# A change to a kernel

A Trainium2 kernel in raw Bass. Each change is traced through the code before it is run; then its result is given, and at the end why.

## The inputs

From the reference program:

~~~python
D_MODEL = 1024
BATCH = 1
SEQ = 256
DEPTH = 2
CONV_WIDTH = D_MODEL // 2
CONV_GROUPS = 8
CONV_K = 3
HEAD_DIM = 64
ATT_WIDTH = D_MODEL - CONV_WIDTH
ATT_HEADS = ATT_WIDTH // HEAD_DIM
IN_WIDTH = 3 * CONV_WIDTH + 3 * ATT_WIDTH
MOBA_BLOCK = 256
MOBA_TOPK = 3
QUERY_CHUNK = 32
ROPE_THETA = 10000.0
N_GROUPS = 4
EXPERTS_PER_GROUP = 4
N_EXPERTS = N_GROUPS * EXPERTS_PER_GROUP
TOP_K_IN_GROUP = 2
D_FF_EXPERT = D_MODEL // 4
EPS = 1e-6
NEG = -1e30
kernel_name = "hymba_conv_moba_hmoe_adaln"
_drawn_inputs = setup_inputs
def setup_inputs(seed: int = 0) -> dict:
    key = jax.random.key(seed)
    ks = jax.random.split(key, 24)
    f32 = jnp.float32
    D, L = D_MODEL, DEPTH
    def nrm(k, shape, s):
        return jax.random.normal(k, shape, f32) * s
    x = jax.random.normal(ks[0], (BATCH, SEQ, D), f32)
    c = jax.random.normal(ks[1], (BATCH, D), f32)
    offset = jax.random.randint(ks[2], (BATCH, 1), 0, 4096, dtype=jnp.int32)
    positions = offset + jnp.arange(SEQ, dtype=jnp.int32)[None, :]
    return {
        "x": x,
        "c": c,
        "positions": positions,
        "norm1_g": 1.0 + nrm(ks[3], (L, D), 0.02),
        "norm2_g": 1.0 + nrm(ks[4], (L, D), 0.02),
        "w_ada": nrm(ks[5], (L, D, 6 * D), 0.5 * D ** -0.5),
        "b_ada": nrm(ks[6], (L, 6 * D), 0.02),
        "w_in": nrm(ks[7], (L, D, IN_WIDTH), D ** -0.5),
        "conv_w": nrm(ks[8], (L, CONV_K, CONV_WIDTH), CONV_K ** -0.5),
        "q_norm_g": 1.0 + nrm(ks[9], (L, HEAD_DIM), 0.02),
        "k_norm_g": 1.0 + nrm(ks[10], (L, HEAD_DIM), 0.02),
        "conv_out_g": 1.0 + nrm(ks[11], (L, CONV_WIDTH), 0.02),
        "attn_out_g": 1.0 + nrm(ks[12], (L, ATT_WIDTH), 0.02),
        "w_out": nrm(ks[13], (L, D, D), D ** -0.5),
        "w_router_group": nrm(ks[14], (L, D, N_GROUPS), D ** -0.5),
        "b_router_group": nrm(ks[15], (L, N_GROUPS), 0.01),
        "w_router_expert": nrm(ks[16], (L, D, N_EXPERTS), D ** -0.5),
        "b_router_expert": nrm(ks[17], (L, N_EXPERTS), 0.01),
        "w_gate": nrm(ks[18], (L, N_EXPERTS, D, D_FF_EXPERT), D ** -0.5),
        "w_up": nrm(ks[19], (L, N_EXPERTS, D, D_FF_EXPERT), D ** -0.5),
        "w_down": nrm(ks[20], (L, N_EXPERTS, D_FF_EXPERT, D), D_FF_EXPERT ** -0.5),
    }
def setup_inputs(seed=0):
    import zlib
    import numpy as np
    out = dict(_drawn_inputs(seed))
    spreads = {}
    factors = {'norm1_g': 4.453,
     'norm2_g': 4.272,
     'q_norm_g': 8.0,
     'k_norm_g': 8.0,
     'conv_out_g': 6.026,
     'attn_out_g': 6.671,
     'b_router_group': 6.695,
     'b_router_expert': 8.0}
    for name, (base, spread) in spreads.items():
        noise = np.random.default_rng([zlib.crc32(name.encode()), seed]).standard_normal(out[name].shape)
        drawn = base * np.exp(spread * noise) if base else spread * noise
        out[name] = __import__('jax').numpy.asarray(drawn.astype(out[name].dtype))
    for name, factor in factors.items():
        out[name] = (out[name] * factor).astype(out[name].dtype)
    return out
~~~

## The kernel

This version passes the check below. Parts that the changes do not touch are left out, as marked.

~~~python
from contextlib import ExitStack
import concourse.bass as bass
import numpy as np
from concourse import mybir
ALU = mybir.AluOpType
ACT = mybir.ActivationFunctionType
AX = mybir.AxisListType
F32 = mybir.dt.float32
F32R = mybir.dt.float32r
I32 = mybir.dt.int32
P = 128
EPS = 1e-6
# ... lines 13 to 22 left out
SLOTS = 64
PAIR_BANK = (0, 4, 2, 0)
PASSES = ((0, 0), (0, 1), (1, 0))
def trunk(nc, x, c, positions, norm1_g, norm2_g, w_ada, b_ada, w_in, conv_w, q_norm_g, k_norm_g,
          conv_out_g, attn_out_g, w_out, w_rg, b_rg, w_re, b_re, w_gate, w_up, w_down, out):
    _, S, D = x.shape
    L = norm1_g.shape[0]
    CW = conv_out_g.shape[1]
    AW = attn_out_g.shape[1]
    HD = q_norm_g.shape[1]
    H = AW // HD
    NE, _, F = w_gate.shape[1:]
    NG = w_rg.shape[2]
    EG = NE // NG
    NR = NG + NE
    T = S // P
    KD = D // P
# ... lines 40 to 43 left out
    NP = NE // 2
# ... lines 45 to 55 left out
    with ExitStack() as ctx:
        def sb(name, shape, dt=F32):
            return ctx.enter_context(nc.sbuf_tensor(name, shape, dt))
        def sem(name):
            return ctx.enter_context(nc.semaphore(name))
        ps = ctx.enter_context(nc.psum_tensor("ps", [P, 8, 512], F32))
# ... lines 62 to 64 left out
        mod_rows = sb("mod_rows", [P, 512])
        gates = sb("gates", [P, 2, D])
# ... lines 67 to 70 left out
        qkT = sb("qkT", [P, 2, H // 2, S])
# ... lines 72 to 76 left out
        wflat = work[:, :, :, :].rearrange("p a b c -> p (a b c)")
        hf = wflat[:, 0:KD * S].rearrange("p (k s) -> p k s", k=KD)
        slots_i = wflat[:, 1024:1024 + P].bitcast(I32)
        ang = wflat[:, 512:512 + 3 * T * HH].rearrange("p (a t d) -> p a t d", a=3, t=T)
        ident = sb("ident", [P, P])
        ones = sb("ones", [P, P])
        rowsel = sb("rowsel", [P, 4])
# ... lines 84 to 86 left out
        c_rep = sb("c_rep", [P, KD, 32])
        g_qk = sb("g_qk", [P, L, 2, HD])
        mix_col = sb("mix_col", [P, KC, 5 * L])
# ... lines 90 to 96 stand in the diff
        invf = sb("invf", [P, HH])
# ... lines 98 to 101 left out
        before = sb("before", [P, P])
        slots = sb("slots", [P, P])
        tri = sb("tri", [P, EG, EG])
# ... lines 105 to 110 stand in the diff
        oh1 = sb("oh1", [P, T, NE])
        oh2 = sb("oh2", [P, T, NE])
        pick = sb("pick", [P, 2, T, NE])
# ... lines 114 to 119 stand in the diff
        xn_hi = act_hi[:, :, :].rearrange("p k s -> p (k s)").rearrange("p (t d) -> p t d", t=T)
        xn_lo = act_lo[:, :, :].rearrange("p k s -> p (k s)").rearrange("p (t d) -> p t d", t=T)
        hg = (qkT[:, :, :, :].rearrange("p w c s -> p (w c) s"),
              cbc[:, :, :, :].rearrange("p a c s -> p (a c) s"))
        sel = whi[:, 0:2, :]
        selT = wlo[:, 0:2, :].rearrange("p a (b s) -> p (a b) s", s=P)
        y_hi, y_lo = whi[:, 2, :], wlo[:, 2, :]
        y_f = v_sb[:, :, :].rearrange("p t d -> p (t d)")
# ... lines 128 to 144 stand in the diff
        unit_used = sem("unit_used")
# ... lines 146 to 148 left out
        ada_used = sem("ada_used")
        mod_evac = sem("mod_evac")
        mod_sum = sem("mod_sum")
        mod_read = sem("mod_read")
        mod_ready = sem("mod_ready")
# ... lines 154 to 188 left out
        row_added = sem("row_added")
# ... lines 190 to 195 stand in the diff
        count_done = sem("count_done")
# ... lines 197 to 199 left out
        comb_ready = sem("comb_ready")
# ... lines 201 to 227 left out
        res_ready = sem("res_ready")
        act_step = sem("act_step")
        dve_step = sem("dve_step")
        pool_step = sem("pool_step")
        X_LOADS = 16 * 5 * NE
        chunks = [("A0", 0), ("A1", 0)]
# ... lines 234 to 248 stand in the diff
            stream += [("w", l, u) for u in range(12, 16)]
            stream += [("a", chunk_of[("M", l)], k) for k in range(KD)]
# ... lines 251 to 262 left out
        for unit in stream:
# ... lines 264 to 266 left out
            counts[r] += 32 if unit[0] == "g" or unit[0] == "a" and unit[1] < 2 else 16
            ring_slot[unit], landed[unit] = r, counts[r]
            pos += 1
        block = ctx.enter_context(nc.Block())
        NPAR = 4 + 4 * L
        NLINES = 6
        @block.sync
        def _(sp):
            def load(unit):
                kind, l, i = unit
                r = ring_slot[unit]
                dst = raw[:, r, :]
                if kind == "a":
                    which, layer = chunks[l]
                    row = ada_v[layer, :, i, :]
                    if which in ("A0", "A1"):
                        c0 = 512 * int(which == "A1")
                        for j in range(2):
                            sp.dma_start(dst.rearrange("p (j v n) -> p j v n", j=2, v=2)[:, j, :, :],
                                         ada_v[layer, :, 2 * i + j, 0:2 * D].rearrange("p (v n) -> p v n", v=2)
                                         [:, :, c0:c0 + 512]).then_inc(raw_full[r], 16)
                        return
                    if which == "G":
                        src = row.rearrange("p (g n) -> p g n", g=2)[:, :, 2 * D:3 * D]
                        dst = dst.rearrange("p (g n) -> p g n", g=2)
                    else:
                        src = row[:, 0:2 * D] if which == "A" else row[:, 3 * D:5 * D]
                    sp.dma_start(dst, src).then_inc(raw_full[r], 16)
                elif kind == "w" and i < 12:
                    blk, half = in_unit(i)
                    sp.dma_start(dst.rearrange("p (k n) -> p k n", k=4),
                                 win_v[l, :, 4 * half:4 * half + 4, blk * 512:(blk + 1) * 512]
                                 ).then_inc(raw_full[r], 16)
                elif kind == "w":
                    s, half = (i - 12) // 2, i % 2
                    sp.dma_start(dst.rearrange("p (k n) -> p k n", k=2),
                                 wout_v[l, s, :, 2 * half:2 * half + 2, :]).then_inc(raw_full[r], 16)
                elif kind == "g":
                    e, h = i
                    parts = dst.rearrange("p (g k f) -> p g k f", g=2, k=4)
                    for g, w in enumerate((gate_v, up_v)):
                        sp.dma_start(parts[:, g, :, :], w[l, e, h]).then_inc(raw_full[r], 16)
                else:
                    sp.dma_start(dst.rearrange("p (k n) -> p k n", k=2), down_v[l, i]
                                 ).then_inc(raw_full[r], 16)
            def wait_free(unit):
                kind, l, i = unit
# ... lines 314 to 321 left out
            def extra_loads(l):
                sp.wait_ge(over_known, l + 1)
                with sp.If(sp.value_load(over_i[0:1, l:l + 1], min_val=0, max_val=1) > 0):
                    sp.wait_ge(gu_used, 2 * NP * (l + 1))
                    for e in range(NE):
                        for part in range(3):
                            sp.wait_ge(x_used, 3 * NE * l + 3 * e + part)
                            if part < 2:
                                dst = stage.rearrange("p (g k f) -> p g k f", g=2, k=4)
# ... lines 331 to 352 left out
        def _(pool):
# ... lines 354 to 359 left out
            pool.memset(ident[:, :], 0.0).then_inc(pool_step, 1)
            pool.memset(ones[:, :], 1.0)
            pool.wait_ge(pool_step, 1)
            pool.affine_select(out=ident[:, :], in_=ident[:, :], compare_op=ALU.not_equal, fill=1.0,
                               base=0, pattern=[[-1, P]], channel_multiplier=1).then_inc(const_ready, 1)
            pool.memset(mask[:, :], 0.0).then_inc(pool_step, 1)
            pool.memset(before[:, :], 0.0).then_inc(pool_step, 1)
            pool.memset(tri[:, :, :], 0.0).then_inc(pool_step, 1)
            pool.wait_ge(pool_step, 4)
# ... lines 369 to 374 stand in the diff
            for a in (0, 256):
                last = pool.affine_select(out=mask[:, a:a + P], in_=mask[:, a:a + P], compare_op=ALU.is_ge,
                                          fill=NEG, base=0, pattern=[[-1, P]], channel_multiplier=1)
# ... lines 378 to 392 stand in the diff
            def link(ins):
                steps[0] += 1
                ins.then_inc(act_step, 1)
                act.wait_ge(act_step, steps[0])
            def lines(dst, src):
                act.dma_start(dst, src).then_inc(lines_in, 16)
# ... lines 399 to 405 left out
            def split_half(l, i):
                n = HALVES * l + i
                unit = ("w", l, i // 2)
                r = ring_slot[unit]
                act.wait_ge(raw_full[r], landed[unit])
                if n >= RING:
                    act.wait_ge(unit_used, n - RING + 1)
                if l > 0 and i < RING and slot(n) < 3:
                    act.wait_ge(scatter_done, NP * l)
                act.activation(whi[:, slot(n), :], raw[:, r, (i % 2) * 1024:(i % 2 + 1) * 1024], ACT.Copy
                               ).then_inc(hi_done, 1)
            def split(l, u):
                split_half(l, 2 * u)
                split_half(l, 2 * u + 1)
            def ada_out(kind, l):
                q = chunk_of[(kind, l)]
# ... lines 422 to 435 stand in the diff
                               bias=eps_col).then_inc(rstd_root, 1)
            def norm_evac(m, banks):
                act.wait_ge(mod_ready, m + 2 if m > 0 else 1)
# ... lines 439 to 455 left out
            for bank in (2, 3):
                act.wait_ge(xT_done, bank + 1)
                ins = act.activation(hf[:, 2 * bank:2 * bank + 2, :],
# ... lines 459 to 466 stand in the diff
            act.wait_ge(mod_ready, 2)
# ... lines 468 to 473 left out
            for l in range(L):
                n0 = HALVES * l
                m = 2 * l
                if l > 0:
                    for t in range(T):
                        root(m, t)
# ... lines 480 to 486 stand in the diff
                    bank = (4, 0)[w]
# ... lines 488 to 507 left out
                split(l, 10)
                split(l, 11)
# ... lines 510 to 515 stand in the diff
                    act.activation(qkT[:, w, :, :],
                                   ps[:, bank:bank + 2, :].rearrange("p a (b s) -> p (a b) s", s=S),
# ... lines 518 to 535 left out
                split(l, 13)
# ... lines 537 to 543 stand in the diff
                pT_out(3)
# ... lines 545 to 644 left out
        def _(dve):
            steps = [0]
            def link(ins):
                steps[0] += 1
                ins.then_inc(dve_step, 1)
                dve.wait_ge(dve_step, steps[0])
# ... lines 651 to 655 left out
            def split_half(l, i):
                n = HALVES * l + i
                dve.wait_ge(hi_done, n + 1)
                dve.tensor_tensor(wlo[:, slot(n), :],
                                  raw[:, ring_slot[("w", l, i // 2)], (i % 2) * 1024:(i % 2 + 1) * 1024],
                                  whi[:, slot(n), :].bitcast(F32), ALU.subtract).then_inc(lo_done, 1)
            def split(l, u):
                split_half(l, 2 * u)
                split_half(l, 2 * u + 1)
# ... lines 665 to 668 left out
            def token_scale(m, t):
                dve.wait_ge(rstd_root, T * m + t + 1)
                link(dve.reciprocal(stat[:, t:t + 1], stat[:, 2 + t:3 + t]))
                dst, src = tokmaj[:, t, :], res[:, t, :]
                if m % 2:
                    dst = dst.rearrange("p (h k q) -> p h q k", h=2, k=4)
# ... lines 675 to 703 left out
            for t in range(T):
# ... lines 705 to 710 stand in the diff
            dve.tensor_copy(mod_col[:, :, :, :],
                            ps[:, 4, 0:16 * L * KD].rearrange("p (h k r) -> p h k r", h=2, k=KD))
            link(dve.tensor_copy(mix_col[:, :, :], ps[:, 4, 16 * L * KD:16 * L * KD + 5 * L * KC]
                                 .rearrange("p (j r) -> p j r", j=KC)))
            def first_modulation(a):
                dve.wait_ge(mod_sum, a + 1)
                ks = slice(4 * a, 4 * a + 4)
                dve.tensor_tensor(mod_t[:, 0, :, ks], ps[:, 7, 0:8].rearrange("p (j v) -> p v j", v=2),
                                  mod_col[:, 0, ks, 0:2].rearrange("p j v -> p v j"), ALU.add).then_inc(mod_read, 1)
                dve.wait_ge(mod_read, a + 1)
                dve.scalar_tensor_tensor(out=mod_t[:, 0, 1, ks], in0=mod_t[:, 0, 1, ks], scalar=1.0,
                                         in1=mod_col[:, 0, ks, 6 * L], op0=ALU.add, op1=ALU.mult
                                         ).then_inc(mod_ready, 1)
            def modulation(kind, l):
                h = 0 if kind == "A" else 1
                step = steps_before[chunk_of[(kind, l)]]
                dve.wait_ge(mod_sum, step + 1)
                dve.tensor_tensor(mod_t[:, h, :, :].rearrange("p v (a j) -> p v a j", a=2),
                                  ps[:, 7, 0:16].rearrange("p (j v a) -> p v a j", j=4, v=2),
                                  mod_col[:, h, :, 6 * l + 3 * h:6 * l + 3 * h + 2]
                                  .rearrange("p (a j) v -> p v a j", a=2), ALU.add).then_inc(mod_read, 1)
                dve.wait_ge(mod_read, step + 1)
# ... lines 733 to 743 stand in the diff
                    js = slice(2 * bank, 2 * bank + 2)
                    link(dve.tensor_copy(act_hi[:, js, :], hf[:, js, :]))
# ... lines 746 to 753 stand in the diff
            for l in range(L):
# ... lines 755 to 758 left out
                if l > 0:
                    activation_parts(l, range(4))
# ... lines 761 to 767 stand in the diff
                        for half in range(2):
                            hs = slice(half * HH, half * HH + HH)
# ... lines 770 to 787 left out
                for t in range(T):
# ... lines 789 to 791 left out
                    parts = [wflat[:, s * 1024:(s + 1) * 1024] for s in range(2)]
# ... lines 793 to 813 left out
                def softmax_max(u):
                    dve.wait_ge(scores_done, 4 * l + u + 1)
                    b0 = PAIR_BANK[u]
                    rows = work[:, u // 2, 2 * (u % 2):2 * (u % 2) + 2, :]
# ... lines 818 to 843 left out
                for j in range(KC):
# ... lines 845 to 848 left out
                    for k in (1, 2):
                        link(dve.scalar_tensor_tensor(out=cc[:, j, :], in0=cg[:, j, k:k + S], scalar=taps[k],
                                                      in1=cc[:, j, :], op0=ALU.mult, op1=ALU.add))
# ... lines 852 to 861 stand in the diff
                    ins = dve.scalar_tensor_tensor(out=cc[:, j, :], in0=cc[:, j, :],
# ... lines 863 to 866 left out
                dve.tensor_tensor(act_lo[:, 0:KC, :], cc, act_hi[:, 0:KC, :].bitcast(F32),
                                  ALU.subtract).then_inc(ymc_ready, 1)
# ... lines 869 to 885 left out
                dve.tensor_tensor(act_lo[:, KC:KD, :], hf[:, KC:KD, :], act_hi[:, KC:KD, :].bitcast(F32),
                                  ALU.subtract).then_inc(yma_ready, 1)
                def residual(t, n):
                    cols = slice(n * 512, (n + 1) * 512)
                    link(dve.tensor_tensor(tokmaj[:, t, cols], ps[:, 2 * t + n, :], gates[:, 0, cols], ALU.mult))
# ... lines 891 to 896 stand in the diff
                dve.wait_ge(row_done, 2 * l + 2)
# ... lines 898 to 904 left out
                dve.tensor_tensor(stat[:, 1:2], stat[:, 60:61], stat[:, 61:62], ALU.add).then_inc(rstd_sum, 1)
                dve.wait_ge(rstd_root, T * m + 2)
                dve.reciprocal(stat[:, 1:2], stat[:, 3:4]).then_inc(rstd_ready, 1)
                dve.wait_ge(mod_ready, m + 2)
# ... lines 909 to 915 left out
                for t in range(T):
                    dve.wait_ge(xhi_ready, T * l + t + 1)
                    dve.tensor_tensor(xn_lo[:, t, :], tokmaj[:, t, :], xn_hi[:, t, :].bitcast(F32),
                                      ALU.subtract).then_inc(xlo_ready, 1)
                def wide(ap, n):
# ... lines 921 to 928 stand in the diff
                own = fives.unsqueeze(3).to_broadcast([P, T * (NG + 1), EG, EG])
# ... lines 930 to 964 left out
                dve.tensor_tensor(stat[:, 36:38], col(54), col(52), ALU.subtract).then_inc(rexp_in, 1)
# ... lines 966 to 970 left out
                dve.tensor_copy(over_i[:, l:l + 1], over[:, NE:NE + 1]).then_inc(over_known, 1)
# ... lines 972 to 974 left out
                link(dve.tensor_tensor(col(60), col(60), col(58), ALU.mult))
                link(dve.reciprocal(col(60), col(60)))
# ... lines 977 to 987 stand in the diff
                        dve.wait_ge(down_used, 2 * (NP * l + p) + n + 1)
                        if p > 0:
                            dve.wait_ge(ylo_ready, 2 * (NP * l + p - 1) + n + 1)
# ... lines 991 to 993 left out
                    for n in range(2):
                        dve.wait_ge(yhi_ready, 2 * (NP * l + p) + n + 1)
                        cols = slice(n * 512, (n + 1) * 512)
                        dve.tensor_tensor(y_lo[:, cols], y_f[:, cols], y_hi[:, cols].bitcast(F32), ALU.subtract
                                          ).then_inc(ylo_ready, 1)
# ... lines 999 to 1006 stand in the diff
                y_parts(NP - 1)
# ... lines 1008 to 1010 left out
                dve.wait_ge(scatter_done, NP * (l + 1))
                for t in range(T):
                    row = res[:, t, :].rearrange("p (a b) -> p a b", a=2)
                    dve.tensor_tensor(row, row, ps[:, 4 + 2 * t:6 + 2 * t, :], ALU.add).then_inc(moe_added, 1)
# ... lines 1015 to 1032 left out
                with dve.Else():
                    dve.sem_inc(x_step, x_steps[0] // (l + 1))
                    dve.sem_inc(x_hid, NE)
                    dve.sem_inc(x_added, T)
                dve.drain().then_inc(res_ready, 1)
                if l + 1 < L:
                    dve.wait_ge(res_ready, l + 1)
                    for t in range(T):
                        square_sum(t, slice(0, D), stat[:, t:t + 1]).then_inc(rstd_sum, 1)
        @block.tensor
        def _(pe):
# ... lines 1044 to 1051 stand in the diff
                    for i in range(4):
                        row = 2 * k + i // 2 if q < 2 else k
                        ins = pe.matmul(ps[32 * i:32 * i + 32, 6, :], c_rep[:, row, :],
                                        raw[:, ring_slot[unit], i * 512:(i + 1) * 512],
                                        start=(k == 0), stop=(k == chunk_units[q] - 1), skip_group_check=True)
                    ins.then_inc(ada_used, 1)
            def first_cols(a):
                pe.wait_ge(mod_evac, a + 1)
                if a > 0:
                    pe.wait_ge(mod_read, a)
                for j in range(4):
                    ins = pe.matmul(ps[:, 7, 2 * j:2 * j + 2], mod_rows[:, j * P:(j + 1) * P], rowsel2[:, :],
                                    start=True, stop=True)
# ... lines 1065 to 1085 stand in the diff
                    pe.wait_ge(xn_ready[t], m + 1)
# ... lines 1087 to 1093 left out
            def wait_half(l, i):
                n = HALVES * l + i
                pe.wait_ge(lo_done, n + 1)
# ... lines 1097 to 1103 stand in the diff
                for k in range(KD):
                    rows = mod_lines[:, k * P:(k + 1) * P] if h == 0 else mod_lines[:, (k // 4) * 512 + k % 4:
                                                                                  (k // 4 + 1) * 512:4]
                    c0 = 8 * L * (KD * h + k)
                    pe.transpose(ps[:, 4, c0:c0 + 8 * L], rows, ident[0:8 * L, 0:8 * L])
            for j in range(KC):
                c0 = 16 * L * KD + 5 * L * j
# ... lines 1111 to 1116 stand in the diff
            for l in range(L):
# ... lines 1118 to 1120 left out
                for u in range(6):
# ... lines 1122 to 1127 left out
                    for half in range(2):
                        w = wait_half(l, 2 * u + half)
                        if i == 0:
                            pe.wait_ge(act_ready, 4 * l + 2 * part + half + 1)
                        elif i == 1 and part == 0 and half == 0:
                            pe.wait_ge(act_ready, 4 * l + 2)
                        for kk in range(2):
                            k = 4 * part + 2 * half + kk
                            for t in range(T):
                                for p, (pa, pw) in enumerate(PASSES):
                                    ins = pe.matmul(ps[:, bank + t, :], acts[pa][:, k, t * P:(t + 1) * P],
# ... lines 1139 to 1151 stand in the diff
                        for kk in range(2):
                            k = 2 * half + kk
# ... lines 1154 to 1182 left out
                def scores(u):
                    for h, bank, _ in heads(u):
                        rows = slice((h % 2) * HD, (h % 2) * HD + HD)
# ... lines 1186 to 1215 left out
                ada_acc("G", l, range(4, 8))
# ... lines 1217 to 1227 stand in the diff
                for j in range(KC):
                    ins = pe.matmul(ps[:, 4, 0:S], ones[:, :], cb[:, j, :], start=(j == 0), stop=(j == KC - 1))
# ... lines 1230 to 1232 left out
                def out_half(s, half, t, ns):
                    w = wait_half(l, 24 + 4 * s + half)
# ... lines 1235 to 1261 left out
                for half in range(4):
                    out_half(1, half, 1, (1,)).then_inc(unit_used, 1)
                m = 2 * l + 1
                if l + 1 < L:
                    ada_acc("A", l + 1, range(0, 4))
                pe.wait_ge(row_added, 4 * l + 4)
# ... lines 1268 to 1282 stand in the diff
                pe.wait_ge(asg_ready, l + 1)
                pe.matmul(ps[:, 5, 0:T * NE], before[:, :], asg[:, :, :].rearrange("p t e -> p (t e)"), start=True,
                          stop=False, skip_group_check=True)
                pe.matmul(ps[:, 5, NE:2 * NE], ones[:, :], asg[:, 0, :], start=False, stop=True,
                          skip_group_check=True).then_inc(place_done, 1)
# ... lines 1288 to 1306 left out
                def gate_up(p, h):
# ... lines 1308 to 1315 left out
                    for kk in range(4):
# ... lines 1317 to 1319 left out
                        for i in range(2):
                            c0 = (p % 2) * P + i * SLOTS
                            ins = pe.matmul(ps[i * SLOTS:(i + 1) * SLOTS, 0, :], hg[p // 2 % 2][:, k, c0:c0 + SLOTS],
                                            ws[i][:, :, kk, :], start=(k == 0), stop=(k == KD - 1),
                                            skip_group_check=True)
                    ins.then_inc(gu_used, 1)
                def hid_transpose(p):
# ... lines 1327 to 1333 stand in the diff
                    pe.wait_ge(hidT_ready, E + 1)
# ... lines 1335 to 1339 left out
                    for n in range(2):
                        if p > 0:
                            pe.wait_ge(yg_ready, 2 * (E - 1) + n + 1)
                        for kk in range(2):
                            for i in range(2):
                                c0 = kk * D + n * 512
# ... lines 1346 to 1370 left out
                if l + 1 < L:
                    pe.wait_ge(mod_ready, m + 3)
# ... lines 1373 to 1379 left out
                        ins.then_inc(selT_done, 1)
# ... lines 1381 to 1388 stand in the diff
                    if p > 0:
# ... lines 1390 to 1404 left out
                with pe.If(pe.value_load(over_i[0:1, l:l + 1], min_val=0, max_val=1) > 0):
                    pe.wait_ge(yg_ready, 2 * NP * (l + 1))
                    for k in range(KD):
                        for t in range(T):
                            c0 = (k % 2) * S + t * P
# ... lines 1410 to 1461 left out
~~~

## The check

Each version is built for the chip and then run in the instruction-level simulator with its race detector on. The run must end, and the outputs must be finite and agree with the reference within bounds. A version can fail by a data race, a semaphore race, a deadlock, NaN or inf, wrong values, a read of memory that it has not written, or a refusal by the build. The simulator fills memory that was never written with NaN and refuses most reads of bytes that still belong to an earlier tile.

## Change 1, to the kernel above

~~~diff
--- before.py
+++ after.py
@@ -90,7 +90,8 @@
         mod_col = sb("mod_col", [P, 2, KD, 8 * L])
         mix_rows = cc.rearrange("p k s -> p (k s)")[0:5 * L, 0:CW]
         mod_lines = cb.rearrange("p k s -> p (k s)")[0:8 * L, 0:D]
-        r_w = sb("r_w", [P, L, KD, NR])
+        r_w = sb("r_w", [P, L, KD, 32])
+        r_sum = sb("r_sum", [P, NR])
         r_b = sb("r_b", [P, L, NR])
         pos_i = sb("pos_i", [P, T], I32)
         pos_f = sb("pos_f", [P, T])
@@ -105,6 +106,7 @@
         lg = sb("lg", [P, T, NR])
         beat = wflat[:, 2048:2208].rearrange("p (g a b) -> p g a b", a=EG, b=EG)
         tie = wflat[:, 2208:2368].rearrange("p (g a b) -> p g a b", a=EG, b=EG)
+        logit4 = wflat[:, 2368:2368 + S]
         rnk = sb("rnk", [P, T, NR])
         goh = sb("goh", [P, T, NG])
         asg = sb("asg", [P, T, NE])
@@ -114,6 +116,7 @@
         slot_of = sb("slot_of", [P, T, NE])
         gexp = sb("gexp", [P, T, NG])
         combine = sb("combine", [P, T, NE])
+        comb_parts = sb("comb_parts", [P, T, NP, 2, 2], F32R)
         cw = sb("cw", [P, NP])
         over = sb("over", [P, NE + 1])
         over_i = sb("over_i", [P, L], I32)
@@ -128,17 +131,25 @@
         sil = wflat[:, 0:2 * F].rearrange("p (b f) -> p b f", b=2)
         hid = wflat[:, 2 * F:4 * F].rearrange("p (b f) -> p b f", b=2)
         hidT = wflat[:, 1024:1536].rearrange("p (b k s) -> p b k s", b=2, k=2)
+        r_land = qkT[:, :, :, :].rearrange("p w c s -> p (w c s)")
+        rg_in = r_land[:, 0:64].rearrange("p (l h n) -> p l h n", l=L, h=2)
+        re_in = r_land[:, 64:320].rearrange("p (l h n) -> p l h n", l=L, h=2)
         stage = qkT[:, :, :, :].rearrange("p w c s -> p (w c s)")
         hfx = hg[1]
         hidT_x = wflat[:, 1536:2048].rearrange("p (t k s) -> p t k s", t=2, k=2)
+        gate_line = nc.dram_tensor("gate_line", [L, 4, 512], F32).ap()
         c_landed = sem("c_landed")
         x_landed = sem("x_landed")
         pos_in = sem("pos_in")
         par_in = sem("par_in")
+        rw_ready = sem("rw_ready")
         lines_in = sem("lines_in")
         lines_T = sem("lines_T")
         raw_full = [sem(f"raw_full{r}") for r in range(RAW)]
         gate_bias = sem("gate_bias")
+        gate_row_ready = sem("gate_row_ready")
+        gate_out = sem("gate_out")
+        gate_full = sem("gate_full")
         out_done = sem("out_done")
         hi_done = sem("hi_done")
         lo_done = sem("lo_done")
@@ -190,6 +201,9 @@
         yT_done = sem("yT_done")
         yf_ready = sem("yf_ready")
         yma_ready = sem("yma_ready")
+        rows_done = sem("rows_done")
+        rows_ready = sem("rows_ready")
+        rsum_ready = sem("rsum_ready")
         logit_done = sem("logit_done")
         asg_ready = sem("asg_ready")
         place_done = sem("place_done")
@@ -234,15 +248,15 @@
         for l in range(L):
             chunks += [("G", l), ("M", l)] + ([("A", l + 1)] if l + 1 < L else [])
         chunk_of = {q: i for i, q in enumerate(chunks)}
-        steps_before = [sum(2 if kind == "G" else 1 for kind, _ in chunks[:i]) for i in range(len(chunks))]
+        steps_before = [sum(1 for kind, _ in chunks[:i] if kind != "G") for i in range(len(chunks))]
         chunk_units = [4 if kind in ("A0", "A1") else KD for kind, _ in chunks]
         units_before = [sum(chunk_units[:i]) for i in range(len(chunks) + 1)]
         def in_unit(u):
             return (IN_ORDER[u % 3], u // 3) if u < 6 else (IN_ORDER[u // 2], u % 2)
         def slot(n):
             return (n + 1) % RING
-        stream = [("a", 0, k) for k in range(4)] + [("w", 0, u) for u in range(3)]
-        stream += [("a", 1, k) for k in range(4)]
+        stream = [("a", 0, k) for k in range(4)] + [("w", 0, 0), ("w", 0, 1)]
+        stream += [("a", 1, 0), ("a", 1, 1), ("w", 0, 2), ("a", 1, 2), ("a", 1, 3)]
         for l in range(L):
             stream += [("w", l, u) for u in range(3 if l == 0 else 2, 12)]
             stream += [("a", chunk_of[("G", l)], k) for k in range(KD)]
@@ -369,6 +383,7 @@
             for i in range(1, EG):
                 pool.memset(tri[:, i, 0:i], 1.0)
             pool.memset(cg[:, :, 0:2], 0.0)
+            pool.memset(r_w[:, :, :, :], 0.0).then_inc(pool_step, 1)
             pool.affine_select(out=before[:, :], in_=before[:, :], compare_op=ALU.is_ge, fill=1.0,
                                base=0, pattern=[[-1, P]], channel_multiplier=1).then_inc(const_ready, 1)
             pool.iota(slots_i, pattern=[[1, P]], base=0, channel_multiplier=0).then_inc(const_ready, 1)
@@ -378,15 +393,36 @@
             last.then_inc(const_ready, 1)
             def load(dst, src):
                 pool.dma_start(dst, src).then_inc(par_in, 16)
+            pool.wait_ge(ada_used, units_before[1])
             load(g_qk[:, :, 0, :], q_norm_g.partition_broadcast(P))
             load(g_qk[:, :, 1, :], k_norm_g.partition_broadcast(P))
+            pool.wait_ge(mod_ready, 2)
             load(r_b[:, :, 0:NG], b_rg.partition_broadcast(P))
             load(r_b[:, :, NG:NR], b_re.partition_broadcast(P))
+            pool.wait_ge(pool_step, 5)
             for l in range(L):
-                for w, c0, c1 in ((w_rg, 0, NG), (w_re, NG, NR)):
-                    rows = w[l].rearrange("(h p k) n -> h p k n", h=2, k=4)
+                for w, dst in ((w_rg, rg_in), (w_re, re_in)):
+                    rows = w[l].rearrange("(h p k) n -> h p (k n)", h=2, k=4)
                     for h in range(2):
-                        load(r_w[:, l, 4 * h:4 * h + 4, c0:c1], rows[h])
+                        load(dst[:, l, h, :], rows[h])
+            pool.wait_ge(par_in, 16 * NPAR)
+            pool.tensor_copy(r_w[:, :, :, 0:NG], rg_in.rearrange("p l h (k n) -> p l (h k) n", k=4))
+            pool.tensor_copy(r_w[:, :, :, NG:NR], re_in.rearrange("p l h (k n) -> p l (h k) n", k=4)
+                             ).then_inc(rw_ready, 1)
+            for l in range(L):
+                pool.wait_ge(mod_sum, steps_before[chunk_of[("G", l)]])
+                for g in range(2):
+                    c0 = (3 * g + 2) * D
+                    pool.dma_start(mod_rows[64 * g:64 * g + 33:32, :],
+                                   b_ada[l, c0:c0 + D].rearrange("(h n) -> h n", h=2)).then_inc(gate_bias, 16)
+                pool.wait_ge(gate_row_ready, l + 1)
+                pool.dma_start(gate_line[l], mod_rows[0:97:32, :]).then_inc(gate_out, 16)
+                pool.wait_ge(gate_out, 16 * (l + 1))
+                if l > 0:
+                    pool.wait_ge(res_ready, l)
+                pool.dma_start(gates[:, :, :].rearrange("p g n -> p (g n)"),
+                               gate_line[l].rearrange("r n -> (r n)").partition_broadcast(P)
+                               ).then_inc(gate_full, 16)
         @block.scalar
         def _(act):
             steps = [0]
@@ -422,14 +458,9 @@
                 act.wait_ge(ada_used, units_before[q + 1])
                 if q > 0:
                     act.wait_ge(mod_sum, steps_before[q])
+                if kind == "M":
+                    act.wait_ge(gate_full, 16 * (l + 1))
                 act.activation(mod_rows[:, :], ps[:, 6, :], ACT.Copy).then_inc(mod_evac, 1)
-            def gate_biases(l):
-                if l > 0:
-                    act.wait_ge(res_ready, l)
-                for h in range(2):
-                    c0 = (3 * h + 2) * D
-                    act.dma_start(gates[:, h, :], b_ada[l, c0:c0 + D].partition_broadcast(P)
-                                  ).then_inc(gate_bias, 16)
             def root(m, t):
                 act.wait_ge(rstd_sum, T * m + t + 1)
                 act.activation(stat[:, 2 + t:3 + t], stat[:, t:t + 1], ACT.Sqrt, scale=1.0 / D,
@@ -459,8 +490,9 @@
                                      ps[:, bank, :].rearrange("p (j s) -> p j s", j=2), ACT.Copy)
             ins.then_inc(hf_raw, 1)
             ada_out("A0", 0)
+            split_half(0, 0)
             norm_evac(0, range(2))
-            split(0, 0)
+            split_half(0, 1)
             split(0, 1)
             split(0, 2)
             ada_out("A1", 0)
@@ -480,7 +512,6 @@
                     norm_evac(m, range(4))
                     for i in (3, 4, 5):
                         split_half(l, i)
-                gate_biases(l)
                 split(l, 3)
                 def qk_out(w):
                     act.wait_ge(unit_used, n0 + 8 + 2 * w)
@@ -510,6 +541,7 @@
                 act.wait_ge(unit_used, n0 + 20)
                 act.activation(cc, ps[:, 0:2, :].rearrange("p a (b s) -> p (a b) s", s=S),
                                ACT.Copy).then_inc(proj_evac, 1)
+                act.wait_ge(rw_ready, 1)
                 for w in range(2):
                     act.wait_ge(qkT_done, 2 * l + w + 1)
                     bank = (4, 0)[w]
@@ -537,7 +569,6 @@
                 pT_out(0)
                 exps(2)
                 pT_out(1)
-                ada_out("G", l)
                 pT_out(2)
                 exps(3)
                 split(l, 14)
@@ -705,6 +736,11 @@
                 square_sum(t, slice(0, D), stat[:, t:t + 1]).then_inc(rstd_sum, 1)
             dve.wait_ge(const_ready, 5)
             dve.tensor_copy(slots[:, :], slots_i)
+            dve.tensor_tensor(r_sum[:, :], ident[:, 0:NR], ident[:, 32:32 + NR], ALU.add).then_inc(rsum_ready, 1)
+            for i in (2, 3):
+                dve.wait_ge(rsum_ready, i - 1)
+                dve.tensor_tensor(r_sum[:, :], r_sum[:, :], ident[:, 32 * i:32 * i + NR], ALU.add
+                                  ).then_inc(rsum_ready, 1)
             for t in range(T):
                 token_scale(0, t)
             dve.wait_ge(lines_T, 1)
@@ -733,11 +769,11 @@
                 dve.scalar_tensor_tensor(out=mod_t[:, h, 1, :], in0=mod_t[:, h, 1, :], scalar=1.0,
                                          in1=mod_col[:, h, :, (6 + h) * L + l], op0=ALU.add, op1=ALU.mult
                                          ).then_inc(mod_ready, 1)
-            def gate_add(l, h):
-                dve.wait_ge(mod_sum, steps_before[chunk_of[("G", l)]] + h + 1)
+            def gate_row(l):
+                q = chunk_of[("G", l)]
+                dve.wait_ge(ada_used, units_before[q + 1])
                 dve.wait_ge(gate_bias, 32 * (l + 1))
-                g2 = gates[:, h, :].rearrange("p (a b) -> p a b", a=2)
-                dve.tensor_tensor(g2, g2, ps[:, 6:8, :], ALU.add).then_inc(mod_read, 1)
+                dve.tensor_tensor(mod_rows[:, :], ps[:, 6, :], mod_rows[:, :], ALU.add).then_inc(gate_row_ready, 1)
             def activation_parts(l, banks):
                 for bank in banks:
                     dve.wait_ge(hf_act, 6 * l + bank + 1)
@@ -746,8 +782,10 @@
                     dve.tensor_tensor(act_lo[:, js, :], hf[:, js, :], act_hi[:, js, :].bitcast(F32),
                                       ALU.subtract).then_inc(act_ready, 1)
             first_modulation(0)
+            split_half(0, 0)
             activation_parts(0, range(2))
-            for u in range(3):
+            split_half(0, 1)
+            for u in range(1, 3):
                 split(0, u)
             first_modulation(1)
             activation_parts(0, range(2, 4))
@@ -761,7 +799,7 @@
                     for i in range(3, 6):
                         split_half(l, i)
                 if l == 0:
-                    dve.wait_ge(par_in, 16 * NPAR)
+                    dve.wait_ge(par_in, 32)
                     dve.wait_ge(crep_ready, 4)
                 for w in range(2):
                     for s in range(2):
@@ -852,10 +890,9 @@
                 softmax_max(3)
                 dve.tensor_tensor(cc, cc, cb, ALU.mult).then_inc(yconv_ready, 1)
                 heads_out(1)
-                gate_add(l, 0)
+                gate_row(l)
                 heads_out(2)
                 split(l, 14)
-                gate_add(l, 1)
                 dve.wait_ge(croot, l + 1)
                 link(dve.reciprocal(cb[:, 1, :], cb[:, 0, :]))
                 for j in range(KC):
@@ -891,6 +928,7 @@
                     dve.tensor_tensor(res[:, t, cols], res[:, t, cols], tokmaj[:, t, cols], ALU.add
                                       ).then_inc(row_added, 1)
                 m = 2 * l + 1
+                dve.wait_ge(gate_full, 16 * (l + 1))
                 dve.wait_ge(row_done, 2 * l + 1)
                 residual(0, 0)
                 residual(0, 1)
@@ -921,8 +959,11 @@
                     return ap.unsqueeze(2).to_broadcast([P, T, n])
                 def col(i):
                     return stat[:, i:i + T]
+                dve.wait_ge(rw_ready, 1)
+                dve.wait_ge(rows_done, l + 1)
+                dve.tensor_copy(logit4, ps[:, 4, 0:S]).then_inc(rows_ready, 1)
                 dve.wait_ge(logit_done, l + 1)
-                link(dve.tensor_tensor(lg[:, :, :], ps[:, 4, 0:64].rearrange("p (t n) -> p t n", t=T)[:, :, 0:NR],
+                link(dve.tensor_tensor(lg[:, :, :], ps[:, 5, 0:64].rearrange("p (t n) -> p t n", t=T)[:, :, 0:NR],
                                        r_b[:, l, :].unsqueeze(1).to_broadcast([P, T, NR]), ALU.add))
                 fives = lg[:, :, :].rearrange("p t n -> p (t n)").rearrange("p (g e) -> p g e", e=EG)
                 other = fives.unsqueeze(2).to_broadcast([P, T * (NG + 1), EG, EG])
@@ -977,11 +1018,16 @@
                 link(dve.tensor_tensor(stat[:, 38:40], stat[:, 36:38], col(60), ALU.mult))
                 dve.tensor_tensor(oh1[:, :, :], oh1[:, :, :], wide(col(60), NE), ALU.mult)
                 link(dve.tensor_tensor(oh2[:, :, :], oh2[:, :, :], wide(stat[:, 38:40], NE), ALU.mult))
-                dve.tensor_tensor(combine[:, :, :], oh1[:, :, :], oh2[:, :, :], ALU.add).then_inc(comb_ready, 1)
+                link(dve.tensor_tensor(combine[:, :, :], oh1[:, :, :], oh2[:, :, :], ALU.add))
+                pairs = combine[:, :, :].rearrange("p t (e i) -> p t e i", i=2)
+                link(dve.tensor_copy(comb_parts[:, :, :, 0, :], pairs))
+                dve.tensor_tensor(comb_parts[:, :, :, 1, :], pairs, comb_parts[:, :, :, 0, :].bitcast(F32),
+                                  ALU.subtract).then_inc(comb_ready, 1)
                 dve.wait_ge(cw_done, l + 1)
                 for i in range(2):
                     rows = slice(SLOTS * i, SLOTS * (i + 1))
-                    ins = dve.tensor_copy(cw[rows, :], ps[rows, 2, i:NE:2])
+                    parts = ps[rows, 2, 0:4 * NP].rearrange("p (e a i) -> p e a i", a=2, i=2)
+                    ins = dve.tensor_reduce(cw[rows, :], parts[:, :, :, i], AX.X, ALU.add)
                 link(ins)
                 def y_parts(p):
                     for n in range(2):
@@ -999,8 +1045,11 @@
                 for p in range(NP):
                     E = NP * l + p
                     dve.wait_ge(sil_done, E + 1)
-                    dve.scalar_tensor_tensor(out=hid[:, p % 2, :], in0=ps[:, 0, F:2 * F], scalar=cw[:, p:p + 1],
-                                             in1=sil[:, p % 2, :], op0=ALU.mult, op1=ALU.mult
+                    dve.scalar_tensor_tensor(out=hid[:, p % 2, :].rearrange("p (k q) -> p q k", k=2),
+                                             in0=ps[:, 0, F:2 * F].rearrange("p (q k) -> p q k", k=2),
+                                             scalar=cw[:, p:p + 1],
+                                             in1=sil[:, p % 2, :].rearrange("p (q k) -> p q k", k=2),
+                                             op0=ALU.mult, op1=ALU.mult
                                              ).then_inc(hid_ready, 1)
                     if p > 0:
                         y_parts(p - 1)
@@ -1044,8 +1093,10 @@
             def ada_acc(kind, l, ks):
                 q = chunk_of[(kind, l)]
                 if ks[0] == 0 and q > 0:
-                    pe.wait_ge(mod_evac, q)
-                    pe.wait_ge(mod_read, steps_before[q])
+                    pe.wait_ge(mod_evac, steps_before[q])
+                    before_q = sum(1 for name, _ in chunks[:q] if name == "G")
+                    if before_q:
+                        pe.wait_ge(gate_row_ready, before_q)
                 for k in ks:
                     unit = ("a", q, k)
                     pe.wait_ge(raw_full[ring_slot[unit]], landed[unit])
@@ -1065,21 +1116,12 @@
                 ins.then_inc(mod_sum, 1)
             def ada_cols(kind, l):
                 q = chunk_of[(kind, l)]
-                pe.wait_ge(mod_evac, q + 1)
-                if q > 0:
+                pe.wait_ge(mod_evac, steps_before[q] + 1)
+                if steps_before[q] > 0:
                     pe.wait_ge(mod_read, steps_before[q])
                 for j in range(4):
                     rows = mod_rows[:, j * P:(j + 1) * P] if kind == "A" else mod_rows[:, j::4]
                     ins = pe.matmul(ps[:, 7, 4 * j:4 * j + 4], rows, rowsel[:, :], start=True, stop=True)
-                ins.then_inc(mod_sum, 1)
-            def ada_gate(l, h):
-                q = chunk_of[("G", l)]
-                pe.wait_ge(mod_evac, q + 1)
-                pe.wait_ge(mod_read, steps_before[q] + h)
-                for n in range(2):
-                    i = 2 * h + n
-                    ins = pe.matmul(ps[:, 6 + n, :], rowsel[:, i:i + 1].to_broadcast([P, P]), mod_rows[:, :],
-                                    start=True, stop=True)
                 ins.then_inc(mod_sum, 1)
             def transposes(m):
                 for t in range(T):
@@ -1097,7 +1139,7 @@
                 return whi[:, slot(n), :], wlo[:, slot(n), :]
             pe.wait_ge(rowsel_ready, 1)
             pe.wait_ge(crep_ready, 2)
-            ada_acc("A0", 0, range(0, 2))
+            ada_acc("A0", 0, range(0, 1))
             pe.wait_ge(const_ready, 2)
             pe.wait_ge(lines_in, 16 * NLINES)
             for h in range(2):
@@ -1111,6 +1153,7 @@
                 ins = pe.transpose(ps[:, 4, c0:c0 + 5 * L], mix_rows[:, j * P:(j + 1) * P],
                                    ident[0:5 * L, 0:5 * L])
             ins.then_inc(lines_T, 1)
+            ada_acc("A0", 0, range(1, 2))
             transposes(0)
             ada_acc("A0", 0, range(2, 4))
             first_cols(0)
@@ -1139,13 +1182,10 @@
                                                     w[pw][:, kk * 512:(kk + 1) * 512],
                                                     start=(k == 0 and p == 0), stop=(k == KD - 1 and p == 2))
                         ins.then_inc(unit_used, 1)
-                    if l == 0 and u == 0:
-                        ada_acc("A1", 0, range(0, 1))
-                    elif l == 0 and u == 1:
-                        ada_acc("A1", 0, range(1, 3))
-                    elif l == 0 and u == 2:
-                        ada_acc("A1", 0, range(3, 4))
-                        first_cols(1)
+                        if l == 0 and u == 2 and half == 0:
+                            first_cols(1)
+                    if l == 0 and u < 2:
+                        ada_acc("A1", 0, range(2 * u, 2 * u + 2))
                 def conv_block(i, bank):
                     for half in range(4):
                         w = wait_half(l, 12 + 4 * i + half)
@@ -1217,11 +1257,9 @@
                 values(0)
                 probs_T(2)
                 values(1)
-                ada_gate(l, 0)
                 pe.wait_ge(yatt_raw, 4 * l + 1)
                 scores(3)
                 values(2)
-                ada_gate(l, 1)
                 probs_T(3)
                 pe.wait_ge(csq_ready, l + 1)
                 pe.wait_ge(yatt_raw, 4 * l + 2)
@@ -1268,15 +1306,22 @@
                 transposes(m)
                 if l + 1 < L:
                     ada_acc("A", l + 1, range(4, 6))
+                pe.wait_ge(rw_ready, 1)
                 for k in range(KD):
                     if k % 2 == 0:
                         if k < 4:
                             pe.wait_ge(hf_act, 6 * l + 4 + k // 2 + 1)
                         else:
                             pe.wait_ge(hf_dve, 2 * l + k // 2 - 1)
-                    for t in range(T):
-                        ins = pe.matmul(ps[:, 4, 32 * t:32 * t + NR], hf[:, k, t * P:(t + 1) * P], r_w[:, l, k, :],
-                                        start=(k == 0 and t == 0), stop=(k == KD - 1), skip_group_check=True)
+                    i = 32 * (k % 4)
+                    ins = pe.matmul(ps[i:i + 32, 4, 0:S], r_w[:, l, k, :], hf[:, k, :], start=(k < 4),
+                                    stop=(k >= 4), skip_group_check=True)
+                ins.then_inc(rows_done, 1)
+                pe.wait_ge(rsum_ready, 3)
+                pe.wait_ge(rows_ready, l + 1)
+                for t in range(T):
+                    ins = pe.matmul(ps[:, 5, 32 * t:32 * t + NR], logit4[:, t * P:(t + 1) * P], r_sum[:, :],
+                                    start=True, stop=True)
                 ins.then_inc(logit_done, 1)
                 if l + 1 < L:
                     ada_acc("A", l + 1, range(6, 8))
@@ -1327,7 +1372,7 @@
                     E = NP * l + p
                     pe.wait_ge(hid_ready, E + 1)
                     for kk in range(2):
-                        ins = pe.transpose(ps[:, 0, kk * P:(kk + 1) * P], hid[:, p % 2, kk::2], ident[:, :])
+                        ins = pe.transpose(ps[:, 0, kk * P:(kk + 1) * P], hid[:, p % 2, kk * P:(kk + 1) * P], ident[:, :])
                     ins.then_inc(hidT_done, 1)
                 def down(p):
                     E = NP * l + p
@@ -1381,8 +1426,9 @@
                 pe.wait_ge(comb_ready, l + 1)
                 for p in range(NP):
                     for t in range(T):
-                        ins = pe.matmul(ps[:, 2, 2 * p:2 * p + 2], sel[:, t, p * P:(p + 1) * P].bitcast(F32),
-                                        combine[:, t, 2 * p:2 * p + 2], start=(t == 0), stop=(t == T - 1))
+                        ins = pe.matmul(ps[:, 2, 4 * p:4 * p + 4], sel[:, t, p * P:(p + 1) * P],
+                                        comb_parts[:, t, p, :, :].rearrange("p a i -> p (a i)"),
+                                        start=(t == 0), stop=(t == T - 1))
                 ins.then_inc(cw_done, 1)
                 for p in range(NP):
                     q = p // 2 + 1
~~~

### Trace

1. Hunks in order.
- `r_w` becomes [P, L, KD, 32]. New: `r_sum`, `logit4` (wflat 2368:2624), `comb_parts` (F32R), `r_land` views on qkT 0:320, DRAM `gate_line`.
- New semaphores: `rw_ready`, `gate_row_ready`, `gate_out`, `gate_full`, `rows_done`, `rows_ready`, `rsum_ready`.
- `steps_before` counts only non-G chunks; the load stream is reordered.
- Pool: memset of `r_w`; parameter loads split by waits; copies into `r_w`; a per-layer gate round trip through DRAM.
- Scalar: G evacuation and `gate_biases` removed; `split_half(0, 0)` moved; waits on `rw_ready` and `gate_full`.
- Vector: `r_sum`, `gate_row`, `logit4` copy, `comb_parts`, `cw` reduction, permuted `hid`; the `par_in` wait drops to 32.
- Tensor: waits, router in four quadrants of bank 4 then bank 5, contiguous `hid` reads, F32R combine.

2. Space and staging. `r_w` grows by 2·8·12·4 = 768 bytes per partition; the other additions are a few hundred. `rg_in` takes 2·2·16 = 64 and `re_in` 2·2·64 = 256, ending at 320. Scalar's qkT write is preceded by `act.wait_ge(rw_ready, 1)`, after the Pool copies, so the staging is read first.

3. Are the pad columns of `r_w` written? `pool.memset(r_w...)` raises `pool_step` from 4 to 5 and `pool.wait_ge(pool_step, 5)` precedes the copies. Columns 20..31 stay zero. Closed.

4. Router. For k=0, i=0 with start; k=3, i=96; k=4 returns to i=0 accumulating; k=7 ends at 96. Each quadrant of bank 4 gets one starting and one adding matmul. By the Trainium skill's PSUM page a start clears only the bank in the quadrants written, so the four groups do not disturb each other. `r_sum` adds ident columns at 0, 32, 64 and 96, so output n sums partitions n, 32+n, 64+n, 96+n. The count is 1, 2, 3 and PE waits for 3. `rows_done` and `rows_ready` bracket the `logit4` copy. It begins exactly where `tie` ends and lies past hf (0:2048). Earlier readers of bank 5 are partly in omitted lines.

5. Gate path. Chunks A0, A1, G0, M0, A1', G1, M1 give `steps_before` 0, 1, 2, 2, 3, 4, 4. Pool's bias DMA into `mod_rows` waits for mod_sum 2, then 4, the last column matmuls that read it. `gate_row` waits for `ada_used` and both bias DMAs (32, then 64). The second pair is behind mod_sum 4, which lies after gate_row 0, so it cannot fill the first count. Matmul group i lands on partitions 32i, and biases land on 64g and 64g+32: matching rows. `gate_out` is waited on before `gate_line` is read, and M's evacuation waits for `gate_full`, so `mod_rows` is not overwritten early. Layer 1 writes `gates` only after res_ready 1; the residual waits for `gate_full`. Bank 6 is reused by M0 only after mod_evac 2 and gate_row_ready 1.

6. Can the gate chain block? G0's eight units finish on PE before `gate_row(0)` needs them. Pool then completes the DMA chain needing nothing from M0, and Scalar's M evacuation follows. At layer 1 Pool needs res_ready 1, which belongs to finished layer 0. No cycle.

7. Opening order. The stream is A0 units 0..3, w0, w1, a1_0, a1_1, w2, a1_2, a1_3. PE takes u=0, A1 0..1, u=1, A1 2..3, first half of u=2, then `first_cols(1)`. That waits for mod_evac 2; Scalar evacuates A1 after split 2, which needs only w2 loaded and slots. Vector performs split 0 after `first_modulation(0)`, and Scalar's first half precedes `norm_evac`. No wait points backward. The body of `wait_free` is left out.

8. Combine. Columns 4p..4p+3 hold (a, i); the view `(e a i)` with i fixed and a summed gives [64, 8] into `cw`. Both matmul operands are F32R. The high and low parts are linked in order and cw_done separates layers. The reduction output is F32.

9. `hid` layout. Output k·128+q receives source 2q+k; the transpose of block kk thus sees what `kk::2` gave before. Closed.

10. The parameter wait. Pool issues, all on one semaphore with 16 each: two `g_qk` loads, then after `pool.wait_ge(mod_ready, 2)` the two `r_b` loads, then eight router loads. 4+8 = NPAR = 12, and the full wait of 192 is sound. Vector now has `dve.wait_ge(par_in, 32)` in place of `16 * NPAR`, and goes on to use `g_qk`. Can 32 come from anything but the two `g_qk` loads?

11. Test of that question. mod_ready 2 comes from Vector's own `first_modulation(1)`, before its par_in wait, and needs no par_in value. Pool holds no `wait_ge(par_in, 32)` between the `g_qk` and `r_b` loads. So after mod_ready 2 the `r_b` loads may be in flight while Vector stands at its wait. An order such as first `g_qk` load +16, then first `r_b` load +16 reaches 32 with the k-norm half of `g_qk` not landed. One Pool queue does not close it: the DMA page of the Trainium skill says completion order is not given by the queue, and that two in-flight DMAs sharing one semaphore can satisfy a threshold before the earlier has landed. Nothing printed orders the `r_b` increments after Vector's wait.

12. Does timing rescue it? The `g_qk` loads are released at ada_used 4, earlier than mod_ready 2, so in a typical run they land first and the values are right. That is duration, not order. A detector working from ordering sees a partial-count wait that four or more increments can meet. `r_b` itself is safe: its reader waits for `rw_ready`, behind the full count.

13. Weighing. The router, gate trip, combine and stream reorder all close on printed lines, apart from omitted parts. The one open item is `dve.wait_ge(par_in, 32)`: its threshold is met by interchangeable increments, and it is reached early in layer 0. Values would probably be correct on the simulated schedule, so the expected form is a semaphore race. The uncertainty is whether the detector counts loads from one queue as ordered.

Verdict before the run: it fails with a semaphore race (chance of passing: 36 in 100).

### Result

The version failed with a semaphore race.

~~~text
SemaphoreRace: DVE (I-1830) waits for semaphore $103 par_in >= 32, which can be met by Pool (I-819) (incremented it to 16), Pool (I-820) (incremented it to 32) and also by Pool (I-828) (incremented it to 128), Pool (I-829) (incremented it to 144): on hardware the wait may pass after either.
~~~

## Trying a fix

Step 11 found it: Vector's `par_in >= 32` should count Pool I-819 and I-820, at 16 and 32. I-828 and I-829, at 128 and 144, are by count the fourth and fifth router loads. Pool must order every later load behind the first two landings.

~~~diff
--- before.py
+++ after.py
@@ -398,4 +398,5 @@
             load(g_qk[:, :, 1, :], k_norm_g.partition_broadcast(P))
             pool.wait_ge(mod_ready, 2)
+            pool.wait_ge(par_in, 32)
             load(r_b[:, :, 0:NG], b_rg.partition_broadcast(P))
             load(r_b[:, :, NG:NR], b_re.partition_broadcast(P))
~~~

Only two increments exist before Pool's new wait, so 32 means both `g_qk` loads landed. All ten later loads are then ordered after the increments that Vector counts. The final count stays 192, no space is added, and the awaited loads, already issued when Pool reaches the new wait, need nothing more from Vector, so no cycle arises. The remaining risk is a second fault hidden behind this one, in the gate path, the reuse of bank 5 or left-out lines. Chance of passing: 76 in 100.

The patched version passed the check.

The pass confirms that ordering Pool's ten later loads behind both `g_qk` landings closes the race, and no second fault showed in the gate path or bank 5. It does not test the change's hunks one by one, and the patched version was not run on a chip. The patch cures the fault. It gives up the possible overlap of the `g_qk` loads with the later loads on `par_in`. The try's "Pool must order every later load behind the first two landings" is stricter than the rule: ordering the later loads after Vector's wait would also have made them safe.

## Why change 1 failed

The deciding rule is the simulator's for a wait for at least a count: an uncounted increment that could stand in for a counted one is safe only when it is ordered after the wait or after the increments that the wait counted. Before the change the wait was for `16 * NPAR`, which needs all twelve loads, so no uncounted increment existed. After it the ten later loads were uncounted, and the printed code orders them neither after Vector's wait nor after both `g_qk` landings. On a chip Vector could read part of `g_qk` before its load has written it; that is not run.

The trace in hindsight. Steps 10 and 11 decided it and hold. Step 13's doubt, whether loads from one queue count as ordered, is settled by the message for this wait: their increments of `par_in` do not. The run did not contradict steps 4 to 9 on the gate chain, router and combine, which the patched version leaves as they are, and it passed. Step 4 (earlier bank 5 readers) and step 7 (`wait_free`) rested partly on left-out lines.

To carry over. When a wait for all DMA loads on a semaphore is lowered to a partial count, check whether each later load on that semaphore is ordered after the wait, or after the landing of the counted loads; either is enough. If neither holds, give the early group its own semaphore, or make the issuing engine wait for the early group, or until the waiting engine has passed its wait, before it issues the rest.
